# First token block's V projection in fp32 from unnormalised x, reciprocal square roots moved to GpSimd pow, and a reordered opening schedule

A Trainium2 kernel in Tile, reviewed for correctness before it was run.

## The reference

~~~python
import jax, jax.numpy as jnp
from jax import lax
import numpy as np
D_MODEL = 1024
BATCH = 1
SEQ = 1024
DEPTH = 1
GRID_W = 64
N_HEADS = 8
HEAD_DIM = 64
ATTN_WIDTH = N_HEADS * HEAD_DIM
CONV_WIDTH = D_MODEL // 2
CONV_K = 3
WIN_ROWS_MAX = 8
WIN_COLS = 16
Q_COL_BLOCK = 16
KEY_COL_SPAN = 32
D_FF = 4 * D_MODEL
EPS = 1e-6
NEG_INF = -1e30
PROJ_SPLITS = [ATTN_WIDTH, ATTN_WIDTH, ATTN_WIDTH, CONV_WIDTH, CONV_WIDTH, CONV_WIDTH, D_MODEL]
PROJ_WIDTH = 3 * ATTN_WIDTH + 3 * CONV_WIDTH + 2 * D_MODEL
kernel_name = "hybrid_natten2d_shortconv_gated_encoder"
def rms_norm(x, g):
    xf = x.astype(jnp.float32)
    xf = xf * lax.rsqrt(jnp.mean(xf * xf, axis=-1, keepdims=True) + EPS)
    return xf.astype(x.dtype) * g
def _na_indices(rows):
    kr = min(WIN_ROWS_MAX, rows)
    r = np.arange(rows)
    row_start = np.clip(r - kr // 2, 0, rows - kr)
    key_rows = row_start[:, None] + np.arange(kr)[None, :]
    rel_r = key_rows - r[:, None] + WIN_ROWS_MAX - 1
    ncb = GRID_W // Q_COL_BLOCK
    j = np.arange(ncb)
    cb_start = np.clip(j * Q_COL_BLOCK - WIN_COLS // 2, 0, GRID_W - KEY_COL_SPAN)
    key_cols = cb_start[:, None] + np.arange(KEY_COL_SPAN)[None, :]
    q_cols = j[:, None] * Q_COL_BLOCK + np.arange(Q_COL_BLOCK)[None, :]
    win_start = np.clip(q_cols - WIN_COLS // 2, 0, GRID_W - WIN_COLS)
    kc = key_cols[:, None, :]
    col_mask = (kc >= win_start[..., None]) & (kc < win_start[..., None] + WIN_COLS)
    rel_c = np.clip(kc - q_cols[..., None] + WIN_COLS - 1, 0, 2 * WIN_COLS - 2)
    key_tok = key_rows[:, None, :, None] * GRID_W + key_cols[None, :, None, :]
    key_tok = key_tok.reshape(rows, ncb, kr * KEY_COL_SPAN).astype(np.int32)
    mask = np.broadcast_to(col_mask[:, :, None, :], (ncb, Q_COL_BLOCK, kr, KEY_COL_SPAN))
    mask = mask.reshape(ncb, Q_COL_BLOCK, kr * KEY_COL_SPAN)
    return kr, key_tok, rel_r.astype(np.int32), rel_c.astype(np.int32), mask
def neighbourhood_attention(q, k, v, rpb):
    B, S, H, dh = q.shape
    rows = S // GRID_W
    kr, key_tok, rel_r, rel_c, mask = _na_indices(rows)
    ncb = GRID_W // Q_COL_BLOCK
    qb = q.reshape(B, rows, ncb, Q_COL_BLOCK, H, dh)
    kb = k[:, key_tok]
    vb = v[:, key_tok]
    s = jnp.einsum('brjqhd,brjkhd->bhrjqk', qb, kb).astype(jnp.float32) * (dh ** -0.5)
    bias = rpb[:, rel_r[:, None, None, :, None], rel_c[None, :, :, None, :]]
    bias = bias.reshape(H, rows, ncb, Q_COL_BLOCK, kr * KEY_COL_SPAN).astype(jnp.float32)
    s = jnp.where(jnp.asarray(mask), s + bias[None], NEG_INF)
    p = jax.nn.softmax(s, axis=-1).astype(v.dtype)
    o = jnp.einsum('bhrjqk,brjkhd->brjqhd', p, vb)
    return o.reshape(B, S, H * dh)
def short_gated_conv(cb, cc, ch, w):
    z = cc * ch
    zp = jnp.pad(z, ((0, 0), (1, 1), (0, 0)))
    conv = zp[:, :-2] * w[0] + zp[:, 1:-1] * w[1] + zp[:, 2:] * w[2]
    return cb * conv
def setup_inputs(seed: int = 0) -> dict:
    key = jax.random.key(seed)
    ks = jax.random.split(key, 16)
    f32 = jnp.float32
    def nrm(k, shape, scale):
        return jax.random.normal(k, shape, f32) * scale
    return {
        "x": nrm(ks[0], (BATCH, SEQ, D_MODEL), 1.0),
        "norm1_g": 1.0 + nrm(ks[1], (DEPTH, D_MODEL), 0.02),
        "w_in": nrm(ks[2], (DEPTH, D_MODEL, PROJ_WIDTH), D_MODEL ** -0.5),
        "q_norm_g": 1.0 + nrm(ks[3], (DEPTH, HEAD_DIM), 0.02),
        "k_norm_g": 1.0 + nrm(ks[4], (DEPTH, HEAD_DIM), 0.02),
        "rpb": nrm(ks[5], (DEPTH, N_HEADS, 2 * WIN_ROWS_MAX - 1, 2 * WIN_COLS - 1), 0.5),
        "conv_w": nrm(ks[6], (DEPTH, CONV_K, CONV_WIDTH), CONV_K ** -0.5),
        "w_attn_branch": nrm(ks[7], (DEPTH, ATTN_WIDTH, D_MODEL), ATTN_WIDTH ** -0.5),
        "w_conv_branch": nrm(ks[8], (DEPTH, CONV_WIDTH, D_MODEL), CONV_WIDTH ** -0.5),
        "w_o": nrm(ks[9], (DEPTH, D_MODEL, D_MODEL), D_MODEL ** -0.5),
        "norm2_g": 1.0 + nrm(ks[10], (DEPTH, D_MODEL), 0.02),
        "w_mlp_in": nrm(ks[11], (DEPTH, D_MODEL, D_FF), D_MODEL ** -0.5),
        "w_mlp_out": nrm(ks[12], (DEPTH, D_FF, D_MODEL), D_FF ** -0.5),
    }
def reference(x, norm1_g, w_in, q_norm_g, k_norm_g, rpb, conv_w, w_attn_branch,
              w_conv_branch, w_o, norm2_g, w_mlp_in, w_mlp_out):
    B, S, _ = x.shape
    split_pts = [int(p) for p in np.cumsum(PROJ_SPLITS)]
    for l in range(DEPTH):
        u = rms_norm(x, norm1_g[l])
        proj = u @ w_in[l]
        q, k, v, cb, cc, ch, ga, gb = jnp.split(proj, split_pts, axis=-1)
        q = rms_norm(q.reshape(B, S, N_HEADS, HEAD_DIM), q_norm_g[l])
        k = rms_norm(k.reshape(B, S, N_HEADS, HEAD_DIM), k_norm_g[l])
        v = v.reshape(B, S, N_HEADS, HEAD_DIM)
        y_a = neighbourhood_attention(q, k, v, rpb[l]) @ w_attn_branch[l]
        y_b = short_gated_conv(cb, cc, ch, conv_w[l]) @ w_conv_branch[l]
        merged = jax.nn.sigmoid(ga) * y_a + jax.nn.sigmoid(gb) * y_b
        x = x + merged @ w_o[l]
        h = rms_norm(x, norm2_g[l]) @ w_mlp_in[l]
        x = x + jnp.square(jax.nn.relu(h)) @ w_mlp_out[l]
    return x
_drawn_inputs = setup_inputs
def setup_inputs(seed=0):
    import zlib
    import numpy as np
    out = dict(_drawn_inputs(seed))
    spreads = {}
    factors = {'norm1_g': 2.842, 'q_norm_g': 22.906, 'k_norm_g': 28.354, 'norm2_g': 12.19, 'rpb': 34.065}
    for name, (base, spread) in spreads.items():
        noise = np.random.default_rng([zlib.crc32(name.encode()), seed]).standard_normal(out[name].shape)
        drawn = base * np.exp(spread * noise) if base else spread * noise
        out[name] = __import__('jax').numpy.asarray(drawn.astype(out[name].dtype))
    for name, factor in factors.items():
        out[name] = (out[name] * factor).astype(out[name].dtype)
    return out
~~~

## The kernel before

This version passed the check below.

Parts that the change does not touch are left out, as marked.

~~~python
from contextlib import ExitStack
from itertools import islice
import numpy as np
import concourse.bass as bass
import concourse.tile as tile
from concourse import mybir
from concourse._compat import with_exitstack
F32 = mybir.dt.float32
F16 = mybir.dt.float16
BF16 = mybir.dt.bfloat16
I32 = mybir.dt.int32
AF = mybir.ActivationFunctionType
OP = mybir.AluOpType
AX = mybir.AxisListType.X
D = 1024
S = 1024
H = 8
HD = 64
FF = 4096
EPS = 1e-6
NEG = -1e30
EXP = 0x7F800000
# ... lines 23 to 41 left out
def encoder_block(ctx: ExitStack, tc: tile.TileContext, x, weights, cols, gqk, rel, masks, out):
    nc = tc.nc
    V, A, G, T, SP = nc.vector, nc.scalar, nc.gpsimd, nc.tensor, nc.sync
    base = ctx.enter_context(tc.tile_pool(name="base", bufs=1))
    rawp = ctx.enter_context(tc.tile_pool(name="rawp", bufs=5))
    wsp = ctx.enter_context(tc.tile_pool(name="wsp", bufs=2))
    dram = ctx.enter_context(tc.tile_pool(name="dram", bufs=1, space=bass.MemoryType.DRAM))
    psum = ctx.enter_context(tc.tile_pool(name="psum", bufs=2, space=bass.MemoryType.PSUM))
    ctx.enter_context(tc.manual_schedule())
    banks = {"d": 3, "s": 3, "o": 2}
    def bank(tag):
        return psum.tile([128, 512], F32, name="ps_" + tag, tag=tag, bufs=banks[tag])
    def bank16(tag):
        return psum.tile([128, 1024], F16, name="ps16_" + tag, tag=tag, bufs=banks[tag])
    rc = [0]
    def anybank():
        rc[0] += 1
        return bank("dsodsods"[rc[0] % 8])
    sc = base.tile([128, 512], F32, name="sc")
    sci = sc.bitcast(I32)
    area = {"keep": [0, 0, 144], "prep": [144, 144, 240], "tmp": [240, 240, 512]}
    def cols_of(kind, n):
        a = area[kind]
        if a[1] + n > a[2]:
            assert kind != "keep"
            a[1] = a[0]
        a[1] += n
        return slice(a[1] - n, a[1])
    def keep(n=1):
        return cols_of("keep", n)
    def tmp(n=1):
        return cols_of("tmp", n)
    def at(c, i, n=1):
        return slice(c.start + i, c.start + i + n)
    def mul(a, b, out=None):
        out = out or tmp(a.stop - a.start)
        V.tensor_tensor(sc[:, out], sc[:, a], sc[:, b], op=OP.mult)
        return out
    def pow2(mx, top, s, inv, floor=True, more=0):
        if floor:
            V.tensor_scalar(sc[:, mx], sc[:, mx], 1e-30, None, op0=OP.max)
            yield
        V.tensor_scalar(sci[:, inv], sci[:, mx], EXP, None, op0=OP.bitwise_and)
        yield
        V.tensor_scalar(sci[:, s], sci[:, inv], -1.0, float((254 + top) << 23), op0=OP.mult, op1=OP.add)
        V.tensor_scalar(sci[:, inv], sci[:, inv], 1.0, float(-(top + more) * (1 << 23)), op0=OP.mult, op1=OP.add)
        yield
    fg, bg = [], []
    WAIT = "w"
    def advance(g):
        try:
            return next(g) or True
        except StopIteration:
            return False
    def step(n=1):
        for _ in range(n):
            for g in list(fg):
                if not advance(g):
                    fg.remove(g)
    def tick(n=1):
        for _ in range(n):
            i = 0
            while i < len(bg):
                r = advance(bg[i])
                if not r:
                    bg.pop(i)
                elif r == WAIT and side[0]:
                    i += 1
                else:
# ... lines 111 to 115 left out
    def fill():
        i = 0
        while i < len(bg):
            r = advance(bg[i])
            if not r:
                bg.pop(i)
            elif r != WAIT:
                return True
            elif not side[0]:
                return False
            else:
# ... lines 127 to 131 left out
    def flush():
        forced[0] = True
        while bg:
            tick()
            step()
        forced[0] = False
    late, units, forced, side = [], [0], [False], [False]
    work = [0]
    def apart(mark, n=3, of=units):
        while of[0] < mark + n and not forced[0]:
            yield WAIT
    def built(*chs):
        forced[0] = True
        while not all(ch.split for ch in chs):
            tick()
            step()
        forced[0] = False
    ones, turn = base.tile([128, 132], BF16, name="ones"), [0]
# ... lines 150 to 153 left out
    def all_sum(a, out, bk, floor, lag=1):
        T.matmul(bk[:, 0:1], ones[:, 0:128], a, start=True, stop=True)
        yield
        yield from apart(units[0], lag)
# ... lines 158 to 183 left out
    def load_upto(n):
        while loaded[0] < min(n - held[0], limit[0], len(loads)):
            ch, p = loads[loaded[0]]
            loaded[0] += 1
            t = rawp.tile([128, 1024], F32, name="raw")
            load_into(t[:, :ch.widths[p][0] * ch.widths[p][1]], ch, p)
            ch.raw.append(t)
    class Chunk:
# ... lines 192 to 197 left out
        def prep(self):
# ... lines 199 to 203 left out
            if self.kind in "QKCG":
                self.parts = wsp.tile([128, 2, tot], F16, name="w16_ws", tag="ws")
                for p, (k, w) in enumerate(self.widths):
# ... lines 207 to 211 left out
                    yield
                V.tensor_reduce(sc[:, a], sc[:, at(rm, 0, n)], axis=AX, op=OP.add)
                c = ones_col()
                V.tensor_tensor(c, sc[:, a], sc[:, gm2], op=OP.mult)
                yield from apart(units[0], 2 if self.kind == "Q" else 3)
                yield from all_sum(c, b, bank(self.bank) if self.bank else anybank(), 1e-36, int(self.kind != "Q"))
                yield from pow2_half(b, 14, s, self.inv, more=self.more)
            else:
                yield from self.largest(rm, a, b)
                yield from pow2(b, 14, s, self.inv, False, more=self.more)
            V.tensor_scalar(sc[:, rm], sc[:, self.rows], sc[:, s], None, op0=OP.mult)
            yield
            while done[0] < self.first or self.tag not in wpool:
                yield WAIT
            if self.kind not in "QKCG":
                self.parts = wpool[self.tag].tile([128, 2, tot], F16, name="w16_" + self.tag, tag=self.tag)
            f = o = 0
            todo = []
            for p, (k, w) in enumerate(self.widths):
                todo.append((p, [(i * w, w, rm.start + o + i) for i in range(k)], f))
                f += k * w
                o += k
            prev = None
            for it in todo + [None]:
                if prev:
                    p, parts, f = prev
                    for o, m, c in parts:
                        hi, lo = (self.parts[:, w, f + o:f + o + m] for w in range(2))
                        V.scalar_tensor_tensor(lo, self.raw[p][:, o:o + m], sc[:, c:c + 1], hi,
                                               op0=OP.mult, op1=OP.subtract)
                    done[0] += 1
                    load_upto(done[0] + 5)
                    spend(sum(m + 130 for _, m, _ in parts))
                if it:
                    p, parts, f = it
                    spend(0, sum(m * 7 // 8 + 120 for _, m, _ in parts))
                    for o, m, c in parts:
                        A.activation(self.parts[:, 0, f + o:f + o + m], self.raw[p][:, o:o + m], AF.Copy,
                                     scale=sc[:, c:c + 1])
                prev = it
                self.split = it is None
                yield
        def largest(self, rm, a, b):
            o = 0
            for p, (k, w) in enumerate(self.widths):
                while len(self.raw) <= p:
                    yield WAIT
                V.tensor_reduce(sc[:, at(rm, o, k)], self.raw[p][:, :k * w].rearrange("p (k w) -> p k w", k=k),
                                axis=AX, op=OP.max, apply_absolute_value=True)
                spend(k * w + 180)
                o += k
                yield
            while not self.ready:
                yield WAIT
            mul(rm, self.rows, rm)
            yield
            V.tensor_reduce(sc[:, a], sc[:, rm], axis=AX, op=OP.max, apply_absolute_value=True)
            c = ones_col()
            V.tensor_copy(c, sc[:, a])
            yield from apart(units[0], 3 if self.kind != "O" else 1 + (self is cO[1]))
            yield from all_sum(c, b, bank(self.bank) if self.bank else anybank(), 1e-30)
    def push(*chunks):
        for ch in chunks:
            bg.append(ch.prep())
    rowsA, rowsB, rowsM = keep(4), keep(4), keep(8)
    consts = keep(28)
    g1, g2, gm2 = at(consts, 0, 8), at(consts, 20, 8), keep()
    rows = {"A": lambda j: rowsA, "B": lambda j: rowsB, "O": lambda j: rowsM}
    chunks, offset = {}, 0
    for (kind, j), pieces in plan():
        ch = chunks[kind, j] = Chunk(kind, [(nk, sum(n for _, n in cs)) for _, _, nk, cs in pieces],
                                     {"A": "wa", "B": "wb"}.get(kind, "ws"), rows.get(kind, lambda j: g1)(j),
                                     j if kind == "V" else None, 9 if kind in "VQKCGS" else 0)
        ch.first = len(loads)
        for p, (k, w) in enumerate(ch.widths):
            ch.offs.append(offset)
            if kind != "X" and (kind, j) != ("1", 0) and (kind, j, p) != ("1", 1, 1):
                loads.append((ch, p))
            offset += 128 * k * w
    cG, cS = chunks["G", 0], {n: chunks["S", n] for n in range(1, 8)}
    cV, cConv, cA, cB, cO, c1, c2, c2x = ([chunks[k, j] for j in range(n)] for k, n in
                                              (("V", 2), ("C", 4), ("A", 4), ("B", 4), ("O", 2),
                                               ("1", 16), ("2", 4), ("X", 4)))
    cQ, cK = chunks["Q", 0], chunks["K", 0]
    cG.bank = cA[0].bank = cB[0].bank = "d"
    pqk, pln = ExitStack(), ExitStack()
    wqk = pqk.enter_context(tc.tile_pool(name="pqk", bufs=2, side="right"))
    w1p = pln.enter_context(tc.tile_pool(name="pln", bufs=2, side="right"))
    xt = base.tile([128, 8, D], F32, name="xt", tag="Q")
    u16 = base.tile([128, 4, 2, D], F16, name="u16", tag="K")
    def load_x(b):
        SP.dma_start(xt[:, b], x[b * 128:(b + 1) * 128, :])
    gq = wqk.tile([128, 2, HD], F32, name="gq", bufs=1)
    warm = keep()
    V.memset(sc[:, warm], 1.0)
    A.activation(sc[:, warm], sc[:, warm], AF.Sqrt)
    load_x(0)
    SP.dma_start(sc[:, consts], cols)
    load_upto(2)
    load_x(1)
    load_upto(4)
    load_x(2)
    load_x(3)
    load_upto(5)
    SP.dma_start(gq.rearrange("p a d -> p (a d)"), bass.AP(tensor=gqk.tensor, offset=gqk.offset,
                                                           ap=[[0, 128], [1, 2 * HD]]))
    for b in range(4, 8):
        load_x(b)
    idi = w1p.tile([128, 128], I32, name="idi", bufs=1)
    ident = w1p.tile([128, 128], F16, name="ident", bufs=1)
    G.iota(idi, pattern=[[1, 128]], base=0, channel_multiplier=-1)
    V.tensor_scalar(ident, idi, 0.0, None, op0=OP.is_equal)
    UT = base.tile([128, 2, 8, S], F16, name="uT", tag="U")
    VT = base.tile([128, 8, 2, 512], F16, name="vT", tag="V")
    def gain(g, top, s, inv):
        m = tmp()
        V.tensor_reduce(sc[:, m], g, axis=AX, op=OP.max, apply_absolute_value=True)
        yield
        V.tensor_scalar(sc[:, m], sc[:, m], 2.0 ** -20, None, op0=OP.max)
        yield
        yield from pow2(m, top, s, inv, floor=False)
    def rstd(ss, n, y, top):
        k = ss.stop - ss.start
        v, q = tmp(k), tmp(k)
        V.tensor_scalar(sc[:, v], sc[:, ss], 4.0 ** -top / n, 4.0 ** -top * EPS, op0=OP.mult, op1=OP.add)
        A.activation(sc[:, q], sc[:, v], AF.Sqrt)
        yield
        V.reciprocal(sc[:, y], sc[:, q])
        yield
        V.scalar_tensor_tensor(sc[:, q], sc[:, y], -0.5, sc[:, y], op0=OP.mult, op1=OP.mult)
        yield
        mul(q, v, q)
        yield
        V.scalar_tensor_tensor(sc[:, y], sc[:, q], 1.5, sc[:, y], op0=OP.add, op1=OP.mult)
        yield
    def pow2_half(ss, top, s, inv, more=0):
        V.tensor_scalar(sci[:, ss], sci[:, ss], EXP, None, op0=OP.bitwise_and)
        yield
        V.tensor_scalar(sci[:, ss], sci[:, ss], 1.0, float(1 << 23), op0=OP.mult, op1=OP.add)
        yield
        V.tensor_scalar(sci[:, ss], sci[:, ss], 1, EXP, op0=OP.logical_shift_right, op1=OP.bitwise_and)
        yield
        V.tensor_scalar(sci[:, s], sci[:, ss], -1.0, float((190 + top) << 23), op0=OP.mult, op1=OP.add)
        V.tensor_scalar(sci[:, inv], sci[:, ss], 1.0, float((64 - top - more) << 23), op0=OP.mult, op1=OP.add)
        yield
    def norm(xin, sq, u, y, pool):
        ss = tmp()
        A.activation(sq, xin, AF.Square, accum_out=sc[:, ss])
        yield
        yield from rstd(ss, D, y, 9)
        if pool:
            G.tensor_scalar(u[:, 0], xin, sc[:, y], 1.0, op0=OP.mult, op1=OP.mult)
        else:
            A.activation(u[:, 0], xin, AF.Copy, scale=sc[:, y])
        yield
        V.scalar_tensor_tensor(u[:, 1], xin, sc[:, y], u[:, 0], op0=OP.mult, op1=OP.subtract)
    def ln_turn(u16, b, dst):
        SP.dma_start_transpose(dst[:, :, :, b * 128:(b + 1) * 128].rearrange("p s k t -> p (s k) t"),
                               u16.rearrange("p s k -> p (s k)"))
    PASSES = ((0, 0), (0, 1), (1, 0))
    def group(ps, pairs):
        return [(ps, l, r, i == 0, i == len(pairs) - 1) for i, (l, r) in enumerate(pairs)]
    def tok_mms(ps, act, b, ch, nk, w, c, n=512):
        return group(ps, [(act(sa, k)[:, b * 128:(b + 1) * 128], ch.parts[:, sw, k * w + c:k * w + c + n])
                          for k in range(nk) for sa, sw in PASSES])
    def ch_mms(ps, act, half, ch, nk, w, c):
        return group(ps, [(ch.parts[:, sw, k * w + c:k * w + c + 128], act(sa, k)[:, half * 512:half * 512 + 512])
                          for k in range(nk) for sw, sa in PASSES])
    actU = lambda s, k: UT[:, s, k]
    sgq, isgq = keep(), keep()
    sq = w1p.tile([128, D], F32, name="sq", bufs=1)
    ys = keep(8)
    ln = [norm(xt[:, b], sq, u16[:, b % 4], at(ys, b), b > 0) for b in range(8)]
    GS = dram.tile([128, 4, 4, 2, 512], F16, name="gs")
    turned, formed = [0], [0]
    SFORM = ((6, 0, 0), (7, 1, 0), (9, 2, 0), (9, 0, 1), (10, 3, 0), (10, 1, 1), (12, 2, 1), (13, 3, 1))
    def sforms():
        for mark, n, split in SFORM:
            yield from apart(mark, 0)
            pair = xt[:, n:n + 5:4]
            if not split:
                assert turned[0] >= n + 5
                for b in (n, n + 4):
                    A.activation(xt[:, b], xt[:, b], AF.Copy, scale=sc[:, at(ys, b)])
                z = [xt[:, b, c:c + 512] for b in (n, n + 4) for c in (0, 512)]
                for o, a, b, op in ((3, 2, 3, OP.subtract), (2, 0, 2, OP.subtract),
                                    (0, 3, 0, OP.subtract), (1, 1, 0, OP.add)):
                    G.tensor_tensor(z[o], z[a], z[b], op=op)
                continue
            v = wqk.tile([128, 4, 2, 512], F16, name="s16", bufs=3)
            v4 = v.rearrange("p (b h) w c -> p b h w c", b=2)
            f = pair.rearrange("p b (h c) -> p b h c", h=2)
            A.activation(v4[:, :, :, 0], f, AF.Copy)
            yield
            V.tensor_tensor(v4[:, :, :, 1], f, v4[:, :, :, 0], op=OP.subtract)
            fg.append(sform_store(n, v))
    def sform_store(n, v):
        yield from apart(units[0], 1)
        A.dma_start(GS[:, n], v)
        formed[0] = n + 1
    def ln_step(b, n=1):
        for _ in range(n):
            advance(ln[b])
    def qk_gain():
        g = gq[:, 0]
# ... lines 417 to 419 left out
    def v_unit(b, ticks):
        ps = bank("ds"[b % 2])
        def post():
            hi, lo = (VT[:, b, s] for s in range(2))
            A.activation(hi, ps, AF.Copy, scale=2.0 ** -20)
            V.scalar_tensor_tensor(lo, ps, 2.0 ** -20, hi, op0=OP.mult, op1=OP.subtract)
        unit(group(ps, [(UT[:, sa, k, b * 128:(b + 1) * 128], vhome[0][:, :, sw, k * 256:(k + 1) * 256])
                        for k in range(8) for sa, sw in PASSES]), post, 0, ticks)
    def turn_row(b, s):
        pt = bank16("o")
        for k in range(8):
            T.transpose(pt[:, k * 128:(k + 1) * 128], u16[:, b, s, k * 128:(k + 1) * 128], ident)
        def copy():
            o, i = UT[:, s, :, b * 128:(b + 1) * 128], pt.rearrange("p (k t) -> p k t", k=8)
            if s == 0:
                A.activation(o, i, AF.Copy)
            else:
                V.tensor_copy(o, i)
        return copy
    def v_begin(ch):
        ch.rm, ch.a, ch.b, ch.s = (cols_of("prep", i) for i in (8, 1, 1, 1))
        ch.inv = keep()
    def v_sum(ch, c):
        ch.sum = bank("o")
        T.matmul(ch.sum[:, 0:1], ones[:, 0:128], c, start=True, stop=True)
    def v_scale(ch, floor, power):
        V.tensor_scalar(sc[:, ch.b], ch.sum[:, 0:1], floor, None, op0=OP.max)
        for _ in power:
            pass
        V.tensor_scalar(sc[:, ch.rm], sc[:, g1], sc[:, ch.s], None, op0=OP.mult)
    def v_part(ch, s, ks):
        for k in ks:
            p, o = k // 4, k % 4 * 256
            hi, lo = (ch.parts[:, w, k * 256:(k + 1) * 256] for w in range(2))
            raw, c = ch.raw[p][:, o:o + 256], sc[:, at(ch.rm, k)]
            if s == 0:
                A.activation(hi, raw, AF.Copy, scale=c)
            else:
                V.scalar_tensor_tensor(lo, raw, c, hi, op0=OP.mult, op1=OP.subtract)
                if k % 4 == 3:
                    done[0] += 1
                    if ch.half == 0:
                        load_upto(done[0] + 5)
    vps, vn = {}, {}
    def v_mms(b, j, ks, *passes):
        if (b, j) not in vps:
            vps[b, j], vn[b, j] = bank("ds"[b % 2 if b < 2 else j]), 0
        for k in ks:
            for sa, sw in passes:
                n = vn[b, j] = vn[b, j] + 1
                T.matmul(vps[b, j][:, :256], UT[:, sa, k, b * 128:(b + 1) * 128],
                         vhome[0][:, j, sw, k * 256:(k + 1) * 256], start=n == 1, stop=n == 24)
        if n == 24:
            units[0] += 1
    def v_post(b, j, s):
        hi, lo = (VT[:, b, w, 256 * j:256 * j + 256] for w in range(2))
        if s == 0:
            A.activation(hi, vps[b, j][:, :256], AF.Copy, scale=2.0 ** -20)
        else:
            V.scalar_tensor_tensor(lo, vps[b, j][:, :256], 2.0 ** -20, hi, op0=OP.mult, op1=OP.subtract)
    HH, HL, LH = PASSES
    lower, upper, eight = range(4), range(4, 8), range(8)
    V.tensor_reduce(sc[:, gm2], sc[:, g1], axis=AX, op=OP.max, apply_absolute_value=True)
    mul(gm2, gm2, gm2)
    v0, v1 = cV
    vhome.append(wsp.tile([128, 2, 2, 2048], F16, name="w16_v", tag="ws"))
    for j in range(2):
        v_begin(cV[j])
        cV[j].parts = vhome[0][:, j]
    ln_step(0, 7)
    for k, n in (0, 4), (4, 2), (6, 2):
        V.tensor_reduce(sc[:, at(v0.rm, k, n)], v0.raw[k // 4][:, k % 4 * 256:(k % 4 + n) * 256].rearrange(
            "p (k w) -> p k w", k=n), axis=AX, op=OP.max, apply_absolute_value=True)
    turn_row(0, 0)()
    mul(v0.rm, g1, v0.rm)
    V.tensor_reduce(sc[:, v0.a], sc[:, v0.rm], axis=AX, op=OP.max, apply_absolute_value=True)
    c = ones_col()
    V.tensor_copy(c, sc[:, v0.a])
    v_sum(v0, c)
    ln_step(1)
    v_scale(v0, 1e-30, pow2(v0.b, 14, v0.s, v0.inv, False, v0.more))
    ln_step(0)
    v_part(v0, 0, range(3))
    ln_step(1)
    v_part(v0, 0, range(3, 8))
    ln_step(1, 5)
    v_mms(0, 0, (0, 1), HH)
    turn_row(0, 1)()
    v_part(v0, 1, lower)
    v_mms(0, 0, range(2, 7), HH)
    copy = turn_row(1, 0)
    v_mms(0, 0, (7,), HH)
    copy()
    v_mms(0, 0, eight, LH)
    v_mms(0, 0, lower, HL)
    ln_step(2)
    ln_step(1)
    v_mms(1, 0, eight, HH)
    def v1_square(p):
        A.activation(v1.parts[:, 1, 1024 * p:1024 * p + 1024].bitcast(BF16), v1.raw[p], AF.Square,
                     accum_out=sc[:, at(v1.rm, p)])
    v_part(v0, 1, (4,))
    ln_step(2)
    v1_square(0)
    v1_square(1)
    ln_step(3)
    v_part(v0, 1, (5,))
    ln_step(2, 5)
    turn_row(1, 1)()
    v_mms(0, 0, (4, 5), HL)
    v_mms(1, 0, range(6), HL)
    v_part(v0, 1, (6, 7))
    v_mms(1, 0, eight, LH)
    copy = turn_row(2, 0)
    V.tensor_reduce(sc[:, v1.a], sc[:, at(v1.rm, 0, 2)], axis=AX, op=OP.add)
    c = ones_col()
    V.tensor_tensor(c, sc[:, v1.a], sc[:, gm2], op=OP.mult)
    v_sum(v1, c)
    v_mms(0, 0, (6, 7), HL)
    v_mms(1, 0, (6, 7), HL)
    copy()
    v_scale(v1, 1e-36, pow2_half(v1.b, 14, v1.s, v1.inv, v1.more))
    v_part(v1, 0, lower)
    ln_step(2)
    v_mms(2, 0, eight, HH, HL)
    ln_step(3)
    v_part(v1, 0, (4, 5))
    v_part(v1, 1, (0, 1))
    copy = turn_row(2, 1)
    ln_step(3, 5)
    copy()
    v_part(v1, 0, (6, 7))
    for b in 0, 1:
        v_mms(b, 1, lower, HH, LH)
    v_mms(2, 0, eight, LH)
    v_mms(2, 1, lower, HH, LH)
    v_part(v1, 1, (2, 3))
    ln_step(4)
    v_post(0, 0, 0)
    v_post(1, 0, 0)
    ln_step(3)
    ln_turn(u16[:, 3], 3, UT)
    push(cQ)
    ln_step(4)
    v_part(v1, 1, (4, 5))
    tick()
    ln_step(5)
    ln_step(4, 5)
    for b in range(3):
        v_mms(b, 1, upper, HH, LH)
    v_part(v1, 1, (6, 7))
    v_post(2, 0, 0)
    v_post(0, 0, 1)
    ln_step(4)
    ln_turn(u16[:, 0], 4, UT)
    load_upto(8)
    turned[0] = 5
    ln_step(5)
    tick()
    ln_step(6)
    v_post(1, 0, 1)
    v_post(2, 0, 1)
    ln_step(5, 5)
    tick()
    for ks in lower, (4, 5), (6, 7):
        for b in range(3):
            v_mms(b, 1, ks, HL)
    ln_step(6)
    ln_step(5)
    ln_turn(u16[:, 1], 5, UT)
    load_upto(done[0] + 5)
    turned[0] = 6
    ln_step(7)
    for b in range(3):
        v_post(b, 1, 0)
        v_post(b, 1, 1)
    ln_step(6, 5)
    tick()
    ln_step(7)
    ln_step(6)
    ln_turn(u16[:, 2], 6, UT)
    turned[0] = 7
    ln_step(7, 5)
    tick()
    fg.append(qk_gain())
    fg.append(sforms())
    step(2)
    for b in range(3, 8):
        v_unit(b, 8)
        if b == 3:
            ln_step(7)
            ln_turn(u16[:, 3], 7, UT)
            turned[0] = 8
        step(2)
    settle()
    flush()
    def bias_load(p):
        t = wbias.tile([128, 2, 3, 128], F32, name="bias")
        SP.dma_start(t.rearrange("p e b k -> p (e b k)"), rel[p])
        m = wbias.tile([128, 2, 384], F32, name="biasm")
# ... lines 620 to 624 left out
    def qk_vec(ps, inv, kind, res):
        qs = wqk.tile([128, 512], F32, name="qs", bufs=3)
        sq = wqk.tile([128, 512], F32, name="sq", bufs=1)
        A.activation(qs, ps, AF.Copy, scale=sc[:, inv])
        A.activation(sq, qs, AF.Square)
        yield
        ss, y = tmp(8), tmp(8)
        V.tensor_reduce(sc[:, ss], sq.rearrange("p (h d) -> p h d", h=8), axis=AX, op=OP.add)
        yield
        yield from rstd(ss, HD, y, 12 if kind == "q" else 0)
        if kind == "k":
            V.tensor_scalar(sc[:, y], sc[:, y], sc[:, sgq], None, op0=OP.mult)
            yield
        q3 = qs.rearrange("p (h d) -> p h d", h=8)
        V.tensor_tensor(q3, q3, sc[:, y][:, :, None].to_broadcast([128, 8, HD]), op=OP.mult)
        yield
        if kind == "k":
            V.tensor_tensor(q3, q3, gq[:, 0][:, None, :].to_broadcast([128, 8, HD]), op=OP.mult)
        r = 2 if kind == "q" else 1
        t = wqk.tile([128, 8, 2, r, HD], F16, name=kind + "16", tag="q16")
        q4 = q3[:, :, None, :].to_broadcast([128, 8, r, HD])
        A.activation(t[:, :, 0], q4, AF.Copy)
        yield
        V.tensor_tensor(t[:, :, 1], q4, t[:, :, 0], op=OP.subtract)
        res.append(t)
    q16 = {}
    todo = [("q", b) for b in range(8)] + [("k", b) for b in range(8)]
    def finish_qk(n):
        kind, b = todo[n]
        while not q16[n]:
            step()
        dst = QD.rearrange("p a e w t -> p (a e w) t") if kind == "q" else KD
        SP.dma_start_transpose(dst[:, :, b * 128:(b + 1) * 128], q16.pop(n)[0].rearrange("p h w r d -> p (h w r d)"))
    for n, (kind, b) in enumerate(todo):
        ch = cQ if kind == "q" else cK
        if b == 0:
            push(cK if kind == "q" else cConv[0])
        ps = bank("do"[n % 2])
        q16[n] = []
        def post(ps=ps, kind=kind, n=n, ch=ch):
            fg.append(qk_vec(ps, ch.inv, kind, q16[n]))
        unit(tok_mms(ps, actU, b, ch, 8, 512, 0), post, 4, 6 if 4 < n < 8 else 3)
        if n == 3:
            forced[0] = True
            while formed[0] < 4:
                step()
            forced[0] = False
            QD = base.tile([128, 4, 2, 2, S], F16, name="qD", tag="Q")
            KD = base.tile([128, 8, S], F16, name="kD", tag="K")
            pln.close()
            base2 = ctx.enter_context(tc.tile_pool(name="base2", bufs=1))
            BT = base2.tile([128, 2, 4, S], F16, name="bT", tag="B")
            pbias = ExitStack()
            wbias = pbias.enter_context(tc.tile_pool(name="pbias", bufs=2, reuse_waits="tile"))
            mk = wbias.tile([128, 2, 384], BF16, name="mk", bufs=1)
            SP.dma_start(mk, masks)
            cneg, cinv = keep(), keep()
            V.tensor_scalar(sc[:, cneg], sc[:, isgq], -(2.0 ** -15), None, op0=OP.mult)
            V.tensor_scalar(sc[:, cinv], sc[:, sgq], 2.0 ** 15, None, op0=OP.mult)
# ... lines 684 to 692 left out
    def conv_start(j):
        ch = cConv[j]
        ch.cwj = cols_of("prep", 3)
        V.tensor_scalar(sc[:, ch.cwj], sc[:, at(consts, 8 + 3 * j, 3)], sc[:, ch.inv], None, op0=OP.mult)
    conv_start(0)
    push(cConv[1])
    first = [bank("o"), bank("o")]
    for half in range(2):
        unit(ch_mms(first[half], actU, half, cConv[0], 8, 384, 0), None, 8, 4)
        finish_qk(13 + half)
    while not q16[15]:
        step()
    settle()
    finish_qk(15)
    A.activation(sc[:, warm], sc[:, warm], AF.Exp)
    settle()
    drain()
    forced[0] = True
    tick(8)
    forced[0] = False
    pqk.close()
    p2 = ExitStack()
    w2p = p2.enter_context(tc.tile_pool(name="p2", bufs=2, reuse_waits="tile"))
# ... lines 716 to 718 left out
    def conv_post(j, g, half, ps, d):
        ch = cConv[j]
        p3 = ps.rearrange("p (b r c) -> p b r c", b=4, r=16)
        if g == 0:
            if half == 0:
                d["z"] = w2p.tile([128, S + 2], F32, name="z", bufs=1)
                G.memset(d["z"][:, 0:1], 0.0)
                G.memset(d["z"][:, S + 1:S + 2], 0.0)
            A.activation(perm(d["z"][:, 1:S + 1], half), p3, AF.Copy, scale=sc[:, ch.inv])
            spend(0, 600)
            return
        if g == 1:
# ... lines 731 to 733 left out
            if half == 1:
                d["cv"] = w2p.tile([128, S], F32, name="cv", bufs=1)
# ... lines 736 to 804 left out
    SPAN = 2150
# ... lines 806 to 816 left out
    N = len(steps)
# ... lines 818 to 829 left out
    def at_max(s):
# ... lines 831 to 837 left out
        z = d["z"] = w2p.tile([128, 384], F32, name="sz", bufs=5)
# ... lines 839 to 853 left out
    def at_hi(s):
        d = st[s]
        n, e = d["n"], s % 2
        P = d["P"] = w2p.tile([128, 1536], F16, name="P16", bufs=3) if e == 0 else st[s - 1]["P"]
# ... lines 858 to 862 left out
    def at_turn(s):
        d = st[s]
        PT = d["PT"] = w2p.tile([128, 12, 128], F16, name="PT", bufs=6)
        SP.dma_start_transpose(PT[:, :4 * d["n"] // 128], d["P"][:, :4 * d["n"]])
    def at_pv(s):
# ... lines 868 to 871 left out
        O = obank[p, i // 4]
# ... lines 873 to 881 left out
    def at_out(s, low):
        p, i, _ = steps[s]
        if i % 4 == 3:
            O = obank[p, i // 4]
# ... lines 886 to 945 left out
    wpool["wa"] = wpool["wb"] = p3.enter_context(tc.tile_pool(name="wab", bufs=2, reuse_waits="tile"))
    w3p = p3.enter_context(tc.tile_pool(name="p3", bufs=2, reuse_waits="tile"))
    M = (base.tile([128, 8, S], F16, name="mH", tag="K"), base.tile([128, 8, S], F16, name="mL", tag="V"))
    actA = lambda s, k: QD[:, k, 0, s]
    actB = lambda s, k: BT[:, s, k]
    s4T = w3p.tile([128, 2, 4, 512], F16, name="s4T", bufs=1)
    free = lambda o: (lambda s: QD[:, o + s, 1].rearrange("p w t -> p (w t)").rearrange("p (k t) -> p k t", k=4))
    FORM = [lambda s: UT[:, s, 0:4, 0:512], lambda s: UT[:, s, 4:8, 0:512], lambda s: UT[:, s, 0:4, 512:1024],
# ... lines 954 to 981 left out
    def forms_sum(ch, t, gap):
# ... lines 983 to 994 left out
        yield
    def parts(todo, s, then):
        prev = None
        for n, it in enumerate(todo + [None]):
# ... lines 999 to 1015 left out
    def prep_s(n):
        ch = cS[n]
        t = w3p.tile([128, 4, 512], F32, name="gsum", bufs=1)
# ... lines 1019 to 1023 left out
        ch.P = wsp.tile([128, 7, 2, 512], F16, name="w16_s", tag="ws")
        yield from forms_split(ch, t, s, ch.P)
        ch.split = True
    SEVEN = {1: (0, 0), 6: (4, 5), 5: (2, 3), 4: (3, 6), 2: (1, 1), 7: (5, 4), 3: (6, 2)}
# ... lines 1028 to 1047 left out
    def gate_units(n, tail=None):
        sg = w3p.tile([128, 4, 512], F32, name="sg")
# ... lines 1050 to 1086 left out
    for n in range(8):
# ... lines 1088 to 1090 left out
        m = w3p.tile([128, 2, 512], F32, name="m", bufs=1)
# ... lines 1092 to 1105 left out
        else:
            push(cO[0])
            tick(4)
            y = w3p.tile([128, 4, 512], F32, name="gsum", bufs=1)
# ... lines 1110 to 1133 left out
            u2T = base.tile([128, 4, 2, 4, 512], F16, name="u2T", tag="U")
# ... lines 1135 to 1138 left out
            X1 = base.tile([128, 8, D], F32, name="x1", tag="Q")
# ... lines 1140 to 1148 left out
    w4p = p4.enter_context(tc.tile_pool(name="p4", bufs=2, reuse_waits="tile"))
    U2 = (u2T,
          w4p.tile([128, 3, 2, 4, 512], F16, name="u2x", bufs=1))
    HS = [dram.tile([128, 7, 4, 512], F32, name=f"hs{s}") for s in range(4)]
# ... lines 1153 to 1172 left out
    def begin(n):
        if not fv:
            fv[:] = reversed([w4p.tile([128, 7, 2, 512], F16, name="v16", tag="as"),
                              w4p.tile([128, 7, 512], F32, name="form", tag="as")])
# ... lines 1177 to 1179 left out
    PART = ((0, 4), (4, 7))
# ... lines 1181 to 1199 left out
    TAGS = ((base2, "B"), (base, "K"), (base, "V"))
# ... lines 1201 to 1212 left out
    def sums1(q):
# ... lines 1214 to 1218 left out
        elif q % 2 == 0:
            t = wsp.tile([128, 2, 4, 512], F32, name="tsum", tag="ws")
# ... lines 1221 to 1225 left out
    def prep1(q):
# ... lines 1227 to 1230 left out
        P = P1[q] = pool.tile([128, 7 if q else 8, 2, 512], F16, name="w16_1", tag=tag)
# ... lines 1232 to 1235 left out
    SQJ = U2[1][:, 0, :, :, 384:512].rearrange("p s k t -> p (s k) t").bitcast(BF16)
# ... lines 1237 to 1252 left out
    def forms_m():
# ... lines 1254 to 1256 left out
        three = [rawp.tile([128, 1024], F32, name="raw").bitcast(F16).rearrange("p (f i c) -> p f i c", f=2, i=2)
# ... lines 1258 to 1262 left out
        t2 = w4p.tile([128, 2, 512], F16, name="t2", bufs=1)
        t4 = w4p.tile([128, 2, 512], F16, name="t4", bufs=1)
# ... lines 1265 to 1271 left out
        src = {0: w11, 1: w21, 2: w22, 3: w11, 4: w12, 5: w22, 6: w21}
        def hi(f):
            A.activation(place(f, 0), k4(src[f]), AF.Copy, scale=sc[:, s])
        def lo(f):
            V.scalar_tensor_tensor(place(f, 1), k4(src[f]), sc[:, s], place(f, 0), op0=OP.mult, op1=OP.subtract)
        def add(o, a, b):
# ... lines 1278 to 1328 left out
    chain = forms_m()
    def sq(b, half=None):
        if half is None:
            return lambda: square(b, 2 * (b % 4) + b // 4)
# ... lines 1333 to 1355 left out
    fv[1] = wsp.tile([128, 7, 2, 512], F16, name="v16", tag="ws")
# ... lines 1357 to 1402 left out
    def quad(q, c0=0, c1=512):
        need(q)
        if c0 == 0:
# ... lines 1406 to 1408 left out
            AS[q] = w4p.tile([128, 7, 512], F32, name="as", tag="as")
# ... lines 1410 to 1450 left out
    def w2x_load(s):
        pool = later["pool"] if s == 1 else wsp
        X2[s] = pool.tile([128, 4, 1024], F32, name="w2x", tag="w2x" if s == 1 else "ws", bufs=1 if s == 1 else 2)
# ... lines 1454 to 1459 left out
    ORDER = ((0, "w11"), (4, "t2"), (1, "w21"), (5, "t3"), (2, "t1"), (3, "t4"), (6, "w22"))
    def prep2(s):
# ... lines 1462 to 1468 left out
        if s == 0:
            yield from gate(16)
            OPS[16] = TAGS[16 % 3][0].tile([128, 2, 2, 2048], F16, name="ops", tag=TAGS[16 % 3][1])
# ... lines 1472 to 1487 left out
        if s == 0:
            yield from gate(17)
            P = OPS[17] = TAGS[17 % 3][0].tile([128, 2, 2, 2048], F16, name="ops", tag=TAGS[17 % 3][1])
# ... lines 1491 to 1497 left out
        for o, (f, name) in enumerate(ORDER):
# ... lines 1499 to 1502 left out
            if n > 1:
                OPS[i] = pool.tile([128, 2, 2, 2048], F16, name="ops", tag=tag)
            P = OPS[i]
# ... lines 1506 to 1543 left out
    def first2():
        h0 = wsp.tile([128, 2, 4, 512], F32, name="h0", tag="ws")
# ... lines 1546 to 1554 left out
    later["hf"] = base.tile([128, 4, 4, 512], F32, name="hf", tag="U")
# ... lines 1556 to 1563 left out
    w5p = later["pool"] = p5.enter_context(tc.tile_pool(name="p5", bufs=1, reuse_waits="tile"))
    acc = {i: w5p.tile([128, 4, 512], F32, name=f"acc{i}") for i in (1, 6, 7)}
    t2 = w5p.tile([128, 2, 1024], F32, name="t2")
    later["t2"] = lambda: t2
    later["junk"] = w5p.tile([128, 2048], BF16, name="junk")
    combined = set()
    PLACE = {2: ((0, 0),), 4: ((4, 512), (0, 512)), 5: ((4, 0),), 6: ((0, 512),)}
    SUM = {0: 1, 1: 6, 3: 7}
# ... lines 1572 to 1587 left out
    for n in range(28):
        s, o = n // 7, n % 7
        need(16 + n)
        P = OPS.pop(16 + n)
# ... lines 1592 to 1635 left out
def kernel(x, norm1_g, w_in, q_norm_g, k_norm_g, rpb, conv_w, w_attn_branch, w_conv_branch, w_o,
# ... lines 1637 to 1664 left out
    args = {k[3:]: nc.dram_tensor(k, v.shape, mybir.dt.from_np(v.dtype), kind="ExternalInput").ap()
            for k, v in arrays.items()}
    args["out"] = nc.dram_tensor("out_y", (S, D), F32, kind="ExternalOutput").ap()
# ... lines 1668 to 1673 left out
~~~

## The change

The opening of the encoder block is shortened by starting block 0's V projection before its norm exists. The raw x is transposed in fp32, scaled by the norm gain and multiplied with the raw fp32 weights; the row's rstd and the weight scale are applied when PSUM is evacuated. The Sqrt, reciprocal and Newton chain in the first norm and the q/k norms becomes two GpSimd instructions, with `pow` against a column holding -0.5, so each first norm takes four steps. Block 0's normalised halves are formed later and turned by DMA for the other projections.

~~~diff
--- before.py
+++ after.py
@@ -56,11 +56,11 @@
     rc = [0]
     def anybank():
         rc[0] += 1
         return bank("dsodsods"[rc[0] % 8])
-    sc = base.tile([128, 512], F32, name="sc")
+    sc = base.tile([128, 516], F32, name="sc")
     sci = sc.bitcast(I32)
-    area = {"keep": [0, 0, 144], "prep": [144, 144, 240], "tmp": [240, 240, 512]}
+    area = {"keep": [0, 0, 148], "prep": [148, 148, 244], "tmp": [244, 244, 516]}
     def cols_of(kind, n):
         a = area[kind]
         if a[1] + n > a[2]:
             assert kind != "keep"
@@ -303,9 +303,11 @@
         SP.dma_start(xt[:, b], x[b * 128:(b + 1) * 128, :])
     gq = wqk.tile([128, 2, HD], F32, name="gq", bufs=1)
     warm = keep()
     V.memset(sc[:, warm], 1.0)
-    A.activation(sc[:, warm], sc[:, warm], AF.Sqrt)
+    A.activation(sc[:, warm], sc[:, warm], AF.Square)
+    half = keep()
+    G.memset(sc[:, half], -0.5)
     load_x(0)
     SP.dma_start(sc[:, consts], cols)
     load_upto(2)
     load_x(1)
@@ -320,8 +322,11 @@
     idi = w1p.tile([128, 128], I32, name="idi", bufs=1)
     ident = w1p.tile([128, 128], F16, name="ident", bufs=1)
     G.iota(idi, pattern=[[1, 128]], base=0, channel_multiplier=-1)
     V.tensor_scalar(ident, idi, 0.0, None, op0=OP.is_equal)
+    identf = w1p.tile([128, 128], F32, name="identf", bufs=1)
+    V.tensor_scalar(identf, idi, 0.0, None, op0=OP.is_equal)
+    x0T = w1p.tile([128, 8, 128], F32, name="x0T", bufs=1)
     UT = base.tile([128, 2, 8, S], F16, name="uT", tag="U")
     VT = base.tile([128, 8, 2, 512], F16, name="vT", tag="V")
     def gain(g, top, s, inv):
         m = tmp()
@@ -343,8 +348,14 @@
         mul(q, v, q)
         yield
         V.scalar_tensor_tensor(sc[:, y], sc[:, q], 1.5, sc[:, y], op0=OP.add, op1=OP.mult)
         yield
+    def rpow(ss, n, y, top):
+        k = ss.stop - ss.start
+        v = tmp(k)
+        G.tensor_scalar(sc[:, v], sc[:, ss], 4.0 ** -top / n, 4.0 ** -top * EPS, op0=OP.mult, op1=OP.add)
+        G.tensor_tensor(sc[:, y], sc[:, v], sc[:, half].to_broadcast([128, k]), op=OP.pow)
+        yield
     def pow2_half(ss, top, s, inv, more=0):
         V.tensor_scalar(sci[:, ss], sci[:, ss], EXP, None, op0=OP.bitwise_and)
         yield
         V.tensor_scalar(sci[:, ss], sci[:, ss], 1.0, float(1 << 23), op0=OP.mult, op1=OP.add)
@@ -357,9 +368,9 @@
     def norm(xin, sq, u, y, pool):
         ss = tmp()
         A.activation(sq, xin, AF.Square, accum_out=sc[:, ss])
         yield
-        yield from rstd(ss, D, y, 9)
+        yield from rpow(ss, D, y, 9)
         if pool:
             G.tensor_scalar(u[:, 0], xin, sc[:, y], 1.0, op0=OP.mult, op1=OP.mult)
         else:
             A.activation(u[:, 0], xin, AF.Copy, scale=sc[:, y])
@@ -380,9 +391,9 @@
     actU = lambda s, k: UT[:, s, k]
     sgq, isgq = keep(), keep()
     sq = w1p.tile([128, D], F32, name="sq", bufs=1)
     ys = keep(8)
-    ln = [norm(xt[:, b], sq, u16[:, b % 4], at(ys, b), b > 0) for b in range(8)]
+    ln = [norm(xt[:, b], sq, u16[:, b % 4], at(ys, b), True) for b in range(8)]
     GS = dram.tile([128, 4, 4, 2, 512], F16, name="gs")
     turned, formed = [0], [0]
     SFORM = ((6, 0, 0), (7, 1, 0), (9, 2, 0), (9, 0, 1), (10, 3, 0), (10, 1, 1), (12, 2, 1), (13, 3, 1))
     def sforms():
@@ -430,9 +441,9 @@
         for k in range(8):
             T.transpose(pt[:, k * 128:(k + 1) * 128], u16[:, b, s, k * 128:(k + 1) * 128], ident)
         def copy():
             o, i = UT[:, s, :, b * 128:(b + 1) * 128], pt.rearrange("p (k t) -> p k t", k=8)
-            if s == 0:
+            if s == 0 and b == 2:
                 A.activation(o, i, AF.Copy)
             else:
                 V.tensor_copy(o, i)
         return copy
@@ -470,14 +481,39 @@
                 T.matmul(vps[b, j][:, :256], UT[:, sa, k, b * 128:(b + 1) * 128],
                          vhome[0][:, j, sw, k * 256:(k + 1) * 256], start=n == 1, stop=n == 24)
         if n == 24:
             units[0] += 1
+    raised = {}
     def v_post(b, j, s):
         hi, lo = (VT[:, b, w, 256 * j:256 * j + 256] for w in range(2))
+        c = 2.0 ** -20
+        if b == 0:
+            if s == 0:
+                raised[j] = tmp()
+                V.scalar_tensor_tensor(sc[:, raised[j]], sc[:, at(ys, 0)], c, sc[:, cV[j].s], op0=OP.mult, op1=OP.mult)
+            c = sc[:, raised[j]]
         if s == 0:
-            A.activation(hi, vps[b, j][:, :256], AF.Copy, scale=2.0 ** -20)
+            A.activation(hi, vps[b, j][:, :256], AF.Copy, scale=c)
         else:
-            V.scalar_tensor_tensor(lo, vps[b, j][:, :256], 2.0 ** -20, hi, op0=OP.mult, op1=OP.subtract)
+            V.scalar_tensor_tensor(lo, vps[b, j][:, :256], c, hi, op0=OP.mult, op1=OP.subtract)
+    def native_turn():
+        pts = [bank("o") for _ in range(2)]
+        for k in range(8):
+            T.transpose(pts[k // 4][:, k % 4 * 128:k % 4 * 128 + 128], xt[:, 0, k * 128:(k + 1) * 128], identf)
+        for k in range(8):
+            i, c = pts[k // 4][:, k % 4 * 128:k % 4 * 128 + 128], sc[:, at(g1, k)]
+            if k % 2 == 0:
+                A.activation(x0T[:, k], i, AF.Copy, scale=c)
+            else:
+                V.tensor_scalar(x0T[:, k], i, c, None, op0=OP.mult)
+    def native(j, ks):
+        if (0, j) not in vps:
+            vps[0, j] = bank("d")
+        for k in ks:
+            T.matmul(vps[0, j][:, :256], x0T[:, k], cV[j].raw[k // 4][:, k % 4 * 256:k % 4 * 256 + 256],
+                     start=k == 0, stop=k == 7)
+        if k == 7:
+            units[0] += 1
     HH, HL, LH = PASSES
     lower, upper, eight = range(4), range(4, 8), range(8)
     V.tensor_reduce(sc[:, gm2], sc[:, g1], axis=AX, op=OP.max, apply_absolute_value=True)
     mul(gm2, gm2, gm2)
@@ -485,122 +521,113 @@
     vhome.append(wsp.tile([128, 2, 2, 2048], F16, name="w16_v", tag="ws"))
     for j in range(2):
         v_begin(cV[j])
         cV[j].parts = vhome[0][:, j]
-    ln_step(0, 7)
-    for k, n in (0, 4), (4, 2), (6, 2):
+    def v1_square(p):
+        A.activation(v1.parts[:, 1, 1024 * p:1024 * p + 1024].bitcast(BF16), v1.raw[p], AF.Square,
+                     accum_out=sc[:, at(v1.rm, p)])
+    def v0_largest(k, n):
         V.tensor_reduce(sc[:, at(v0.rm, k, n)], v0.raw[k // 4][:, k % 4 * 256:(k % 4 + n) * 256].rearrange(
             "p (k w) -> p k w", k=n), axis=AX, op=OP.max, apply_absolute_value=True)
-    turn_row(0, 0)()
+    native_turn()
+    v0_largest(0, 4)
+    ln_step(0, 2)
+    native(0, lower)
+    v0_largest(4, 2)
+    v0_largest(6, 2)
     mul(v0.rm, g1, v0.rm)
     V.tensor_reduce(sc[:, v0.a], sc[:, v0.rm], axis=AX, op=OP.max, apply_absolute_value=True)
     c = ones_col()
     V.tensor_copy(c, sc[:, v0.a])
     v_sum(v0, c)
+    native(0, upper)
     ln_step(1)
     v_scale(v0, 1e-30, pow2(v0.b, 14, v0.s, v0.inv, False, v0.more))
-    ln_step(0)
-    v_part(v0, 0, range(3))
-    ln_step(1)
-    v_part(v0, 0, range(3, 8))
-    ln_step(1, 5)
-    v_mms(0, 0, (0, 1), HH)
-    turn_row(0, 1)()
+    v_part(v0, 0, range(8))
+    ln_step(1, 2)
+    native(1, lower)
+    copy = turn_row(1, 0)
+    native(1, upper)
     v_part(v0, 1, lower)
-    v_mms(0, 0, range(2, 7), HH)
-    copy = turn_row(1, 0)
-    v_mms(0, 0, (7,), HH)
     copy()
-    v_mms(0, 0, eight, LH)
-    v_mms(0, 0, lower, HL)
-    ln_step(2)
     ln_step(1)
     v_mms(1, 0, eight, HH)
-    def v1_square(p):
-        A.activation(v1.parts[:, 1, 1024 * p:1024 * p + 1024].bitcast(BF16), v1.raw[p], AF.Square,
-                     accum_out=sc[:, at(v1.rm, p)])
-    v_part(v0, 1, (4,))
     ln_step(2)
     v1_square(0)
     v1_square(1)
-    ln_step(3)
-    v_part(v0, 1, (5,))
-    ln_step(2, 5)
-    turn_row(1, 1)()
-    v_mms(0, 0, (4, 5), HL)
-    v_mms(1, 0, range(6), HL)
-    v_part(v0, 1, (6, 7))
-    v_mms(1, 0, eight, LH)
-    copy = turn_row(2, 0)
+    ln_step(2, 2)
+    v_mms(1, 0, lower, HL)
+    copy = turn_row(1, 1)
+    v_part(v0, 1, (4, 5, 6, 7))
+    v_mms(1, 0, upper, HL)
+    copy()
     V.tensor_reduce(sc[:, v1.a], sc[:, at(v1.rm, 0, 2)], axis=AX, op=OP.add)
     c = ones_col()
     V.tensor_tensor(c, sc[:, v1.a], sc[:, gm2], op=OP.mult)
+    v_mms(1, 0, eight, LH)
+    copy = turn_row(2, 0)
     v_sum(v1, c)
-    v_mms(0, 0, (6, 7), HL)
-    v_mms(1, 0, (6, 7), HL)
     copy()
+    ln_step(2)
     v_scale(v1, 1e-36, pow2_half(v1.b, 14, v1.s, v1.inv, v1.more))
+    v_mms(2, 0, eight, HH, HL)
     v_part(v1, 0, lower)
-    ln_step(2)
-    v_mms(2, 0, eight, HH, HL)
     ln_step(3)
+    copy = turn_row(2, 1)
     v_part(v1, 0, (4, 5))
+    copy()
+    ln_step(3, 2)
+    v_part(v1, 0, (6, 7))
     v_part(v1, 1, (0, 1))
-    copy = turn_row(2, 1)
-    ln_step(3, 5)
-    copy()
-    v_part(v1, 0, (6, 7))
-    for b in 0, 1:
-        v_mms(b, 1, lower, HH, LH)
+    v_mms(1, 1, lower, HH, LH)
     v_mms(2, 0, eight, LH)
-    v_mms(2, 1, lower, HH, LH)
     v_part(v1, 1, (2, 3))
     ln_step(4)
     v_post(0, 0, 0)
     v_post(1, 0, 0)
+    v_mms(2, 1, lower, HH, LH)
     ln_step(3)
     ln_turn(u16[:, 3], 3, UT)
     push(cQ)
-    ln_step(4)
+    ln_step(4, 2)
     v_part(v1, 1, (4, 5))
     tick()
-    ln_step(5)
-    ln_step(4, 5)
-    for b in range(3):
+    for b in 1, 2:
         v_mms(b, 1, upper, HH, LH)
     v_part(v1, 1, (6, 7))
     v_post(2, 0, 0)
     v_post(0, 0, 1)
     ln_step(4)
     ln_turn(u16[:, 0], 4, UT)
     load_upto(8)
-    turned[0] = 5
     ln_step(5)
     tick()
-    ln_step(6)
     v_post(1, 0, 1)
     v_post(2, 0, 1)
-    ln_step(5, 5)
+    v_post(0, 1, 0)
+    v_post(0, 1, 1)
+    ln_step(5, 2)
     tick()
     for ks in lower, (4, 5), (6, 7):
-        for b in range(3):
+        for b in 1, 2:
             v_mms(b, 1, ks, HL)
     ln_step(6)
     ln_step(5)
     ln_turn(u16[:, 1], 5, UT)
     load_upto(done[0] + 5)
-    turned[0] = 6
     ln_step(7)
-    for b in range(3):
+    for b in 1, 2:
         v_post(b, 1, 0)
         v_post(b, 1, 1)
-    ln_step(6, 5)
+    ln_step(6, 2)
     tick()
-    ln_step(7)
+    ln_step(0)
     ln_step(6)
     ln_turn(u16[:, 2], 6, UT)
+    ln_step(7, 2)
+    ln_step(0)
+    ln_turn(u16[:, 0], 0, UT)
     turned[0] = 7
-    ln_step(7, 5)
     tick()
     fg.append(qk_gain())
     fg.append(sforms())
     step(2)
@@ -630,9 +657,11 @@
         yield
         ss, y = tmp(8), tmp(8)
         V.tensor_reduce(sc[:, ss], sq.rearrange("p (h d) -> p h d", h=8), axis=AX, op=OP.add)
         yield
-        yield from rstd(ss, HD, y, 12 if kind == "q" else 0)
+        yield from rpow(ss, HD, y, 12 if kind == "q" else 0)
+        yield
+        yield
         if kind == "k":
             V.tensor_scalar(sc[:, y], sc[:, y], sc[:, sgq], None, op0=OP.mult)
             yield
         q3 = qs.rearrange("p (h d) -> p h d", h=8)
~~~

## The check

The check is the build for the chip, then a run in the instruction-level simulator with its race detector on. The run must end, and the outputs must be finite and agree with the reference within bounds. The ways it can end:

A. it passes
B. a data race: two accesses to the same memory (SBUF, PSUM or DRAM) that nothing orders, a PSUM bank conflict among them
C. a semaphore race: a wait that different increments can meet, or an increment or clear that is not ordered with a wait and can change what the wait sees
D. deadlock or hang: instructions wait on each other for ever, whether the build finds the cycle, the simulator stops, or the run times out
E. NaN or inf turns up in an output or on the way
F. wrong values: finite, but they differ from the reference by more than the check allows
G. a read of memory that was never written or still holds another tile's data, or an access out of bounds
H. the build refuses the kernel: no space, an operand or instruction that the hardware rules do not allow, or a check of the builder such as low-precision accumulation
I. the chip stops the program with an error

## The review, before the run

**Least trusted: the name `half`.** The change adds `half = keep()` in the body of `encoder_block`, so `half` is a slice of one column. The new generator `rpow` reads it as a free variable, when it runs: `sc[:, half].to_broadcast([128, k])`. The same function body later contains

`for half in range(2):` / `unit(ch_mms(first[half], ...), None, 8, 4)` / `finish_qk(13 + half)`.

That loop is at function level, not inside a nested def, so it rebinds the same variable to 0 and then 1. The question is whether any `rpow` still runs after that.

`qk_vec` now calls `rpow` on its third advance: qs and sq, then the reduce, then `rpow`. A k block needs nine advances before `res.append(t)`. Blocks 13, 14 and 15 are finished only inside or after the loop, and `while not q16[15]: step()` follows it. Block 15's `post` can append its generator no earlier than the end of unit 15. The visible code between there and the loop (`conv_start(0)`, `push`, two `bank("o")`) never steps. The omitted tail of the n-loop would have to give three steps, and block 12 should already be complete there. So at least block 15 reaches `rpow` with an integer.

`sc[:, 0]` drops a dimension, as `UT[:, s, k]` does elsewhere, and leaves `[128]`. Asking that for `[128, 8]` is a rank mismatch. Trailing alignment would compare 128 with 8, and a truncating broadcast would fail against the `[128, 8]` output. The builder should stop while tracing. If it accepted the operand, the exponent would come from a low keep column, probably `rowsA`: wrong values, or unwritten data.

**Norm steps.** `norm` now has four advances. Blocks 0 to 7 each get four, with hi before its transposes and lo before its turn. Block 4 uses `u16[:, 0]` and is turned before block 0 writes it. All early `rpow` calls see the slice. Safe.

**PSUM "o", two slots.** The order is two native transposes, v0.sum, turn(1,0), turn(1,1), turn(2,0), v1.sum, turn(2,1). Each reuse follows the last read of the tile two before it. Safe.

**PSUM "d" and "s", three slots each.** d holds (0,0), (0,1), (2,0); s holds (1,0), (1,1), (2,1). All are evacuated before `v_unit(3)`. Safe.

**Same-bank reads in `native_turn`.** ScalarE and VectorE alternate on one bank. The Trainium skill's PSUM page says even read against read collides, so this relies on the framework serialising same-bank pairs, which it is described as doing.

**Counts.** (1,0), (2,0), (1,1) and (2,1) each total 24 matmuls. The two native groups each add one unit at k=7, so `units` is still 6 before the v units.

**Raw buffers, five slots.** Each refill follows the last `v_part` read, and the native matmuls come earlier. Safe.

**Transpose and matmul types.** fp32 input, identity and PSUM output agree, and 256 output columns fit one bank. Safe.

**Numerics.** Before, PSUM held x·y·g1·w·s, scaled by 2^-20. Now it holds x·g1·w, and `raised` supplies y·s·2^-20. These are equal. `rpow` gives 2^top·rstd, as before, from a positive argument.

**Overwrites.** `sforms` rescales `xt[:, 0]` only after block 0's final `ln_step`, and `turned` is 7 by then. `raised` columns sit in a 272-column ring and are read soon. Safe.

**Space.** x0T and identf add about 4.5 KiB to a pool closed at n==3. `sc` grows by 16 bytes. Small residual risk. `pow` in a GpSimd tensor_tensor is another small build risk.

Chances: A 7%, B 3%, C 1%, D 2%, E 3%, F 7%, G 4%, H 72%, I 1%.
Forecast: H.

## The result

The version read memory that it had not written, or went out of bounds.

~~~text
RuntimeError: Attempt to read data for sbuf tensor sc_71 (id: 6) accessed memory that's uninitialized
~~~

## The repair

A later version passed the same check. Against the failing version:

~~~diff
--- before.py
+++ after.py
@@ -51,21 +51,21 @@
     banks = {"d": 3, "s": 3, "o": 2}
     def bank(tag):
         return psum.tile([128, 512], F32, name="ps_" + tag, tag=tag, bufs=banks[tag])
     def bank16(tag):
         return psum.tile([128, 1024], F16, name="ps16_" + tag, tag=tag, bufs=banks[tag])
     rc = [0]
     def anybank():
         rc[0] += 1
         return bank("dsodsods"[rc[0] % 8])
-    sc = base.tile([128, 516], F32, name="sc")
+    sc = base.tile([128, 524], F32, name="sc")
     sci = sc.bitcast(I32)
-    area = {"keep": [0, 0, 148], "prep": [148, 148, 244], "tmp": [244, 244, 516]}
+    area = {"keep": [0, 0, 156], "prep": [156, 156, 252], "tmp": [252, 252, 524]}
     def cols_of(kind, n):
         a = area[kind]
         if a[1] + n > a[2]:
             assert kind != "keep"
             a[1] = a[0]
         a[1] += n
         return slice(a[1] - n, a[1])
     def keep(n=1):
         return cols_of("keep", n)
@@ -299,20 +299,20 @@
     w1p = pln.enter_context(tc.tile_pool(name="pln", bufs=2, side="right"))
     xt = base.tile([128, 8, D], F32, name="xt", tag="Q")
     u16 = base.tile([128, 4, 2, D], F16, name="u16", tag="K")
     def load_x(b):
         SP.dma_start(xt[:, b], x[b * 128:(b + 1) * 128, :])
     gq = wqk.tile([128, 2, HD], F32, name="gq", bufs=1)
     warm = keep()
     V.memset(sc[:, warm], 1.0)
     A.activation(sc[:, warm], sc[:, warm], AF.Square)
-    half = keep()
-    G.memset(sc[:, half], -0.5)
+    minus_half = keep(8)
+    G.memset(sc[:, minus_half], -0.5)
     load_x(0)
     SP.dma_start(sc[:, consts], cols)
     load_upto(2)
     load_x(1)
     load_upto(4)
     load_x(2)
     load_x(3)
     load_upto(5)
     SP.dma_start(gq.rearrange("p a d -> p (a d)"), bass.AP(tensor=gqk.tensor, offset=gqk.offset,
@@ -347,19 +347,19 @@
         yield
         mul(q, v, q)
         yield
         V.scalar_tensor_tensor(sc[:, y], sc[:, q], 1.5, sc[:, y], op0=OP.add, op1=OP.mult)
         yield
     def rpow(ss, n, y, top):
         k = ss.stop - ss.start
         v = tmp(k)
         G.tensor_scalar(sc[:, v], sc[:, ss], 4.0 ** -top / n, 4.0 ** -top * EPS, op0=OP.mult, op1=OP.add)
-        G.tensor_tensor(sc[:, y], sc[:, v], sc[:, half].to_broadcast([128, k]), op=OP.pow)
+        G.tensor_tensor(sc[:, y], sc[:, v], sc[:, at(minus_half, 0, k)], op=OP.pow)
         yield
     def pow2_half(ss, top, s, inv, more=0):
         V.tensor_scalar(sci[:, ss], sci[:, ss], EXP, None, op0=OP.bitwise_and)
         yield
         V.tensor_scalar(sci[:, ss], sci[:, ss], 1.0, float(1 << 23), op0=OP.mult, op1=OP.add)
         yield
         V.tensor_scalar(sci[:, ss], sci[:, ss], 1, EXP, op0=OP.logical_shift_right, op1=OP.bitwise_and)
         yield
         V.tensor_scalar(sci[:, s], sci[:, ss], -1.0, float((190 + top) << 23), op0=OP.mult, op1=OP.add)
~~~

## Which parts matter

Each of these was run through the same check:

- only the part of the repair at lines 60 to 62 (from `sc = base.tile([128, 516], F32, name="sc")`) of the failing version: read memory that it had not written, or went out of bounds, as before
- the repair without its part at lines 60 to 62 (from `sc = base.tile([128, 516], F32, name="sc")`) of the failing version: was refused by the build ("AssertionError:  /   line 1522, in prep2: sw, inv = yield from scale_of(sums, 0) /   line 999, in scale_of: b, s, inv = cols_of("prep", 1), cols_of("prep", 1), keep()")

## Why

The fault lies in the operand `sc[:, half].to_broadcast([128, k])` in the new generator `rpow`. The likely mechanism is that the name `half` is bound twice in one function.

`half = keep()` stands in the body of `encoder_block` and is a one-column slice, filled by `G.memset(sc[:, half], -0.5)`. `rpow` is a nested generator, so it looks `half` up when the line runs, not when it is defined. Further down the same body stands `for half in range(2):`, around `unit(ch_mms(first[half], ...), None, 8, 4)` and `finish_qk(13 + half)`. From there on `half` is the integer 0, then 1.

Some `rpow` bodies run that late. `qk_vec` reaches `rpow` on its third advance, and a k block needs nine advances before `res.append(t)`. The loop finishes blocks 13 and 14. Block 15 is finished by `while not q16[15]: step()` and `finish_qk(15)` after it. Its generator cannot be appended before its own matmul unit. Between the n-loop and the half-loop the printed lines contain no `step` call. Whether the left-out lines 684 to 692 advance it further is not visible.

With `half` an integer, the operand starts at column 0 or 1 of `sc`. In the printed code the first `keep` call is `rowsA, rowsB, rowsM = keep(4), keep(4), keep(8)`, so columns 0 and 1 belong to `rowsA`. These are the row factors of the A weights, and `largest` guards their use with `while not self.ready`. Their writer is in left-out lines. If they are filled only after attention, they are unwritten during the k norms. That gives the tool's message: a read of tensor `sc_71` in memory that is "uninitialized".

The first-norm calls all come before the loop and see the slice. They are not the failing reads on this account.

Besides the size lines, the repair does three things. The rename to `minus_half` gives a name that nothing printed rebinds. `keep(8)` with the memset fills eight columns. `at(minus_half, 0, k)` reads exactly k of them, with k equal to 1 or 8, and needs no broadcast. Every exponent read is then a written -0.5, so this cures the fault. Filling columns 0 and 1 with zeros, say, would only have hidden it, because the exponent would still not be -0.5.

The size lines (516 to 524, with the shifted areas) have nothing to do with the fault. Run alone they fail as before. Left out, the build stops in `scale_of`, on a line that calls `keep()`. That fits seven extra columns overflowing the old keep area, where `cols_of` has `assert kind != "keep"`.

The runs do not separate the rename from dropping the broadcast. One alternative is that broadcasting the one-column slice to eight columns walked into its neighbours. The code speaks against this. The next columns handed out after `half` are `sgq`, `isgq` and `ys`, and `ys` is written by the first norms before any q or k block; `qk_gain`, queued before the last V units, presumably fills the other two. A size-one dimension is also broadcast elsewhere, as in `sc[:, y][:, :, None].to_broadcast(...)`. The smallest repair would be the rename alone (not run). Also not settled: why the builder accepted the integer-indexed operand, which columns it covered, and which block read first.

## On a chip

Yes, on the code's account: `pow` would take whatever lies in the wrong columns of `sc` as its exponent, so at least the last k block would be normalised wrongly and the attention output would be wrong without an error. This rests on the code; no run on a chip is shown.

## The review in hindsight

The review named the likely cause and chose another letter. It found that `for half in range(2):` "rebinds the same variable to 0 and then 1", counted nine advances for a k block, and argued that block 15 reaches `rpow` late.

The step that went wrong is "Asking that for `[128, 8]` is a rank mismatch" taken to mean that "The builder should stop while tracing." No printed line shows how `to_broadcast` treats an integer-indexed view, and the build accepted it.

The review also stated the right branch: the exponent "would come from a low keep column, probably `rowsA`: wrong values, or unwritten data". It gave that branch 4% for G and 7% for F against 72% for H. The `while not self.ready` guard in front of `self.rows` hinted that these columns are filled late, which favoured G over F once the build passed.

## What to carry to other kernels

When a change adds a name at function level that a nested generator or closure reads later, search the whole enclosing function for another binding of that name, loop variables included, and count which calls run after it. Then follow the rebound value to the bytes it selects and ask whether they are written by that time. Do not count on the builder to reject an integer-indexed view that is then broadcast: here, on the likely account, it let one through, and the simulator's check for unwritten memory was what stopped it.
